# A change to a kernel

A Trainium2 kernel in Tile for eight cores. Each change is traced through the code before it is run; then its result is given, and at the end why.

## The inputs

From the reference program:

~~~python
D_MODEL = 1024
BATCH = 1
SEQ = 512
DEPTH = 1
PLE_DIM = 256
D_FF = 4 * D_MODEL
EPS = 1e-6
RET_HEADS = 4
RET_DK = 128
RET_DV = 256
RET_CHUNK = 128
RET_QK = RET_HEADS * RET_DK
RET_V = RET_HEADS * RET_DV
ATT_PATTERNS = ((128, 1), (512, 4), (2048, 16))
N_GROUPS = len(ATT_PATTERNS)
ATT_HEADS = 4
ATT_HD = 128
ATT_W = ATT_HEADS * ATT_HD
ROPE_THETA = 10000.0
N_BRANCH = 2
IN_SIZES = (RET_QK, RET_QK, RET_V, RET_V,
            N_GROUPS * ATT_W, N_GROUPS * ATT_W, N_GROUPS * ATT_W,
            N_BRANCH * D_MODEL)
D_IN = int(sum(IN_SIZES))
IN_OFFSETS = tuple(int(o) for o in np.cumsum(IN_SIZES)[:-1])
kernel_name = "hybrid_gated_retention_dilated_attn_block"
_drawn_inputs = setup_float32
def setup_float32(seed: int = 0) -> dict:
    key = jax.random.key(0)
    ks = jax.random.split(key, 20)
    f32 = jnp.float32
    def nrm(k, shape, scale):
        return jax.random.normal(k, shape, f32) * scale
    def gain(k, shape):
        return 1.0 + 0.02 * jax.random.normal(k, shape, f32)
    return {
        "x": nrm(ks[0], (BATCH, SEQ, D_MODEL), 1.0),
        "p": nrm(ks[1], (DEPTH, BATCH, SEQ, PLE_DIM), 1.0),
        "w_in": nrm(ks[2], (DEPTH, D_MODEL, D_IN), D_MODEL ** -0.5),
        "b_gate": nrm(ks[3], (DEPTH, N_BRANCH * D_MODEL), 0.01),
        "g_mix": gain(ks[4], (DEPTH, D_MODEL)),
        "q_gain": gain(ks[5], (DEPTH, N_GROUPS, ATT_HD)),
        "k_gain": gain(ks[6], (DEPTH, N_GROUPS, ATT_HD)),
        "ret_gn": gain(ks[7], (DEPTH, RET_V)),
        "w_ret_out": nrm(ks[8], (DEPTH, RET_V, D_MODEL), RET_V ** -0.5),
        "w_att_out": nrm(ks[9], (DEPTH, ATT_W, D_MODEL), ATT_W ** -0.5),
        "w_o": nrm(ks[10], (DEPTH, D_MODEL, D_MODEL), D_MODEL ** -0.5),
        "g_mlp": gain(ks[11], (DEPTH, D_MODEL)),
        "w_up": nrm(ks[12], (DEPTH, D_MODEL, D_FF), D_MODEL ** -0.5),
        "w_down": nrm(ks[13], (DEPTH, D_FF, D_MODEL), D_FF ** -0.5),
        "g_ple": gain(ks[14], (DEPTH, D_MODEL)),
        "w_ple_proj": nrm(ks[15], (DEPTH, PLE_DIM, D_MODEL), PLE_DIM ** -0.5),
        "w_ple_gate": nrm(ks[16], (DEPTH, D_MODEL, D_MODEL), D_MODEL ** -0.5),
    }
def setup_float32(seed=0):
    import zlib
    import numpy as np
    out = dict(_drawn_inputs(seed))
    spreads = {}
    factors = {'b_gate': 28.29,
     'g_mix': 4.202,
     'q_gain': 39.781,
     'k_gain': 39.525,
     'ret_gn': 21.755,
     'g_mlp': 12.223,
     'g_ple': 200.0,
     'p': 8.0,
     'w_ple_proj': 8.0,
     'w_ple_gate': 8.0}
    for name, (base, spread) in spreads.items():
        noise = np.random.default_rng([zlib.crc32(name.encode()), seed]).standard_normal(out[name].shape)
        drawn = base * np.exp(spread * noise) if base else spread * noise
        out[name] = __import__('jax').numpy.asarray(drawn.astype(out[name].dtype))
    for name, factor in factors.items():
        out[name] = (out[name] * factor).astype(out[name].dtype)
    return out
def setup_inputs():
    return {k: jnp.asarray(v).astype(jnp.bfloat16) for k, v in setup_float32(0).items()}
~~~

## The kernel

This version passes the check below.

~~~python
import numpy as np
import concourse.bass as bass
from concourse import mybir
import concourse.tile as tile
BF = mybir.dt.bfloat16
F32 = mybir.dt.float32
A = mybir.ActivationFunctionType
OP = mybir.AluOpType
G8 = [list(range(8))]
EPS = 1e-6
def input_shard_spec():
    eight = ("core_a", "core_b", "hbm")
    return {
        "w_up": (None, None, eight),
        "w_down": (None, eight, None),
    }
def _slots(par):
    return [par, par + 2, 1 - par, 3 - par]
def _tables():
    import ml_dtypes
    bf = ml_dtypes.bfloat16
    t = np.arange(128)
    att_f = 10000.0 ** (-np.arange(0, 128, 2, dtype=np.float32) / 128)
    ret_f = (1.0 / (10000.0 ** np.linspace(0.0, 1.0, 64, dtype=np.float32))).astype(np.float32)
    rope = np.zeros((2, 128, 2, 4, 128), np.float32)
    masks = np.zeros((2, 128, 2, 6, 128), np.float32)
    MI = ((0, 1, 3, 1, 4, 5), (2, 0, 2, 3, 4, 5))
    rmask = np.zeros((2, 128, 4, 128), np.float32)
    gam = np.zeros((8, 128, 6), np.float32)
    x = t[:, None] - t[None, :]
    for par in range(2):
        sl = _slots(par)
        for s, r in enumerate(sl):
            pos = (4 * t + r).astype(np.float32)
            for i, f in enumerate((att_f, ret_f)):
                ang = (pos[:, None] * f[None, :].astype(np.float32)).astype(np.float64)
                c, sn = np.cos(ang), np.sin(ang)
                rope[par, :, i, s] = np.concatenate([c, sn], 1)
        kinds = []
        for delta in (0, -1, 1, 2 * par - 1):
            d = 4 * x + delta
            kinds.append(np.where((d >= 0) & (d <= 128), 0, -1e30))
        kinds.append(np.where(x >= 0, 0, -1e30))
        kinds.append(np.where((x >= 0) & (x % 4 == 0), 0, -1e30))
        for b in range(2):
            for i in range(6):
                masks[par, :, b, i] = kinds[MI[b][i]]
        for i, delta in enumerate((-1, 0, 2 * par - 1, 0)):
            rmask[par, :, i] = (4 * x + delta >= 0).T
        for h in range(4):
            lg = np.log1p(-np.exp2(-5.0 - h))
            for b in range(2):
                gam[2 * h + par, :, b] = np.exp(lg * (4 * t + sl[b]))
            for s in range(4):
                gam[2 * h + par, :, 2 + s] = np.exp(-lg * (4 * t + sl[s])) * 128 ** -0.5
    return (rope.reshape(2, 128, -1), masks.reshape(2, 128, -1).astype(bf),
            rmask.reshape(2, 128, -1).astype(bf), gam)
def kernel(tc, ins, outs):
    nc = tc.nc
    out = outs[0]
    rope_np, mask_np, rmask_np, gam_np = _tables()
    rope_d = nc.inline_tensor(rope_np, name="rope_tab")
    mask_d = nc.inline_tensor(mask_np, name="mask_tab")
    rmask_d = nc.inline_tensor(rmask_np, name="rmask_tab")
    gam_d = nc.inline_tensor(gam_np, name="gam_tab")
    import ml_dtypes
    ident_d = nc.inline_tensor(np.eye(128, dtype=np.float32).astype(ml_dtypes.bfloat16), name="ident_tab")
    pid = nc.sync.partition_id()
    par = nc.sync.snap(pid % 2)
    hd = nc.sync.snap(pid // 2)
    from contextlib import ExitStack
    with ExitStack() as ctx:
        pool = ctx.enter_context(tc.sbuf_pool(name="main", bufs=1))
        wk = ctx.enter_context(tc.sbuf_pool(name="wk", bufs=3))
        psp = ctx.enter_context(tc.psum_pool(name="ps", bufs=1))
        def T(shape, dt, name, tag=None):
            return pool.tile(shape, dt, name=name, tag=tag or name)
        rot_ = {"z": 0, "t": 0}
        def zps(name="z"):
            rot_["z"] = (rot_["z"] + 1) % 4
            return psp.tile([128, 512], F32, name=name, tag="z%d" % rot_["z"], bufs=1)
        def tps(name="tp"):
            rot_["t"] ^= 1
            return psp.tile([128, 8, 128], BF, name=name, tag="tb" if rot_["t"] else "ta", bufs=1)
        def sps(name="s"):
            return psp.tile([128, 1024], F32, name=name, tag="s", bufs=1)
        ld = nc.sync.dma_start
        x = ins["x"][0]
        w_in = ins["w_in"][0].rearrange("(k p) n -> p k n", p=128)
        ident = T([128, 128], BF, "ident")
        nc.scalar.dma_start(out=ident[:], in_=ident_d[:, :])
        nc.scalar.preload_act_table_set("natural_log_exp_and_others")
        vecs = T([26, 128], BF, "vecs")
        nc.scalar.dma_start(out=vecs[0:8, :], in_=ins["g_mix"].rearrange("o (c p) -> (o c) p", p=128))
        nc.scalar.dma_start(out=vecs[8:16, :], in_=ins["g_mlp"].rearrange("o (c p) -> (o c) p", p=128))
        nc.scalar.dma_start(out=vecs[16:24, :], in_=ins["g_ple"].rearrange("o (c p) -> (o c) p", p=128))
        gains = T([128, 2, 3, 128], BF, "gains")
        xall = T([128, 4, 1024], BF, "xall", "R1")
        xs = [xall[:, s, :] for s in range(4)]
        xv = x.rearrange("(t r) d -> t r d", r=4)
        resid = [par, par + 2, 1 - par, 3 - par]
        def ld_x(s):
            ld(out=xs[s], in_=xv[:, bass.ds(resid[s], 1), :].rearrange("t o d -> t (o d)"))
        wQ = T([128, 8, 1024], BF, "wQ", "R2")
        wV = T([128, 8, 384], BF, "wV")
        wRVG = T([128, 8, 512], BF, "wRVG", "R3")
        wG = T([128, 8, 256], BF, "wG")
        def ldw(tile_, j, base, width=128, reg=None):
            reg = hd if reg is None else reg
            ld(out=tile_[:, :, j:j + width], in_=w_in[:, :, bass.ds(reg * width + base, width)])
        AQ, AK, AV, GL = 3072, 4608, 6144, 7680
        rope = T([128, 2, 4, 128], F32, "rope", "R4")
        def ld_rope(i):
            ld(out=rope[:, i].rearrange("p s c -> p (s c)"),
               in_=rope_d[bass.ds(par, 1), :, i * 512:(i + 1) * 512].rearrange("o p f -> p (o f)"))
        gam = T([128, 6], F32, "gam")
        mask = T([128, 2, 6, 128], BF, "mask")
        rm4 = T([128, 4, 128], BF, "rm4")
        gnb = T([128, 256], BF, "gnb")
        bg = ins["b_gate"].rearrange("o (c p) -> (o c) p", p=128)
        ld(out=vecs[24:26, :], in_=bg[bass.ds(pid * 2, 2), :])
        ld_x(0)
        ld_x(1)
        ldw(wQ, 0, AK)
        ld_x(2)
        ld_x(3)
        ldw(wRVG, 0, 1024, 256)
        ld_rope(0)
        for a, nm in ((1, "k_gain"), (0, "q_gain")):
            ld(out=gains[:, a].rearrange("p g c -> p (g c)"),
               in_=ins[nm].rearrange("o g c -> o (g c)").broadcast_to([128, 384]))
        ldw(wQ, 128, AQ)
        ldw(wQ, 256, AQ + 512)
        ldw(wQ, 384, AK + 512)
        ldw(wQ, 512, AQ + 1024)
        ldw(wQ, 640, AK + 1024)
        ldw(wQ, 768, 512)
        ld_rope(1)
        ld(out=gam[:], in_=gam_d[bass.ds(pid, 1), :, :].rearrange("o p f -> p (o f)"))
        ldw(wQ, 896, 0)
        ldw(wV, 0, AV)
        ld(out=mask[:].rearrange("p b m c -> p (b m c)"), in_=mask_d[bass.ds(par, 1), :, :].rearrange("o p f -> p (o f)"))
        ldw(wV, 128, AV + 512)
        ldw(wV, 256, AV + 1024)
        ld(out=rm4[:].rearrange("p m c -> p (m c)"), in_=rmask_d[bass.ds(par, 1), :, :].rearrange("o p f -> p (o f)"))
        ldw(wRVG, 256, 2048, 256)
        ld(out=gnb[:], in_=ins["ret_gn"][0:1, bass.ds(hd * 256, 256)].broadcast_to([128, 256]))
        ldw(wG, 0, GL, 256, pid)
        xo = T([64, 1024], BF, "xo")
        po = T([64, 256], BF, "po")
        ld(out=xo[:], in_=x[bass.ds(pid * 64, 64), :])
        ld(out=po[:], in_=ins["p"][0, 0][bass.ds(pid * 64, 64), :])
        wro = T([128, 8, 1024], BF, "wro")
        wao = T([128, 4, 1024], BF, "wao")
        wo = T([128, 8, 1024], BF, "wo")
        wup = T([128, 8, 512], BF, "wup")
        wdn = T([128, 4, 1024], BF, "wdn")
        def ldbig(tile_, src, n):
            v = src.rearrange("(k p) n -> p k n", p=128)
            for k in range(0, n, 2):
                ld(out=tile_[:, k:k + 2, :], in_=v[:, k:k + 2, :])
        ldbig(wro, ins["w_ret_out"][0], 8)
        ldbig(wao, ins["w_att_out"][0], 4)
        ldbig(wo, ins["w_o"][0], 4)
        epst = T([128, 1], F32, "epst")
        nc.vector.memset(epst[:], EPS)
        fill = T([128, 512], BF, "fill")
        nc.vector.memset(fill[:], 0.0)
        mhalf = T([128, 2], F32, "mhalf")
        nc.vector.memset(mhalf[:], -0.5)
        ones = T([128, 128], BF, "ones")
        nc.vector.memset(ones[:], 1.0)
        onesf = T([128, 128], F32, "onesf")
        nc.vector.memset(onesf[:], 1.0)
        nl128 = T([128, 1], F32, "nl128")
        nc.vector.memset(nl128[:], -float(np.log(128.0)))
        identf = T([128, 128], F32, "identf")
        st = T([128, 64], F32, "st")
        def rsq(dst, src, n):
            nc.scalar.activation(dst, src, A.Ln, scale=1.0 / n, bias=epst[:])
            return nc.scalar.activation(dst, dst, A.Exp, scale=-0.5)
        def warm(n, after=None):
            w = sps("warm")
            with (tc.issue_after(after.ins) if after is not None else ExitStack()):
                for i in range(n):
                    nc.tensor.matmul(w[:, 0:512], fill[:, 0:128], fill[:], start=True, stop=True)
        warm(7)
        gmv = T([128, 26], F32, "gmv")
        gm, vec = gmv[:, 0:8], gmv[:, 8:26]
        hT = T([128, 8, 512], BF, "hT", "R5")
        lnm = T([128, 4], F32, "lnm")
        lnr = T([128, 4], F32, "lnr")
        rho = T([128, 4], F32, "rho")
        rho2 = T([128, 4], F32, "rho2")
        rhoh = T([128, 4], F32, "rhoh")
        gamr = T([128, 6], F32, "gamr")
        ss = T([128, 4, 8], F32, "ss")
        rr = T([128, 4, 8], F32, "rr")
        qkT = T([128, 6, 2, 128], BF, "qkT")
        k0T = T([128, 2, 128], BF, "k0T")
        rT = T([128, 6, 128], BF, "rT")
        v = T([128, 4, 3, 128], BF, "v")
        rv = T([128, 4, 256], BF, "rv")
        sg = T([128, 2, 256], F32, "sg")
        rhob = T([128, 512], F32, "rhob")
        RST = T([128, 4, 256], BF, "RST")
        yo = T([128, 2, 3, 128], BF, "yo")
        my = T([128, 4], F32, "my")
        nb = T([128, 2], F32, "nb")
        send = T([128, 8, 224], BF, "send")
        gain_of = [gains[:, 1, 0, :], gains[:, 0, 0, :], gains[:, 0, 1, :], gains[:, 1, 1, :], gains[:, 0, 2, :], gains[:, 1, 2, :]]
        w2 = lambda ap: ap.rearrange("p (u c) -> p u c", u=2)
        u2 = lambda ap: ap.rearrange("p j (u c) -> p j u c", u=2)
        SC = 128 ** -0.5
        H = {}
        tasks = {}
        def task(eng, name, dur, deps, fn, *args):
            assert name not in tasks, name
            tasks[name] = (eng, dur, deps.split(), lambda: fn(*args))
        def bank(key, tag, shape=(128, 512), dt=F32):
            H[key] = psp.tile(list(shape), dt, name=key, tag=tag, bufs=1)
            return H[key]
        load = dict(x0=3.8, x1=4.6, k0=6.1, x2=6.8, x3=7.6, rv=9.2, ropeA=10.0, gains=10.6, q0=12.0, q1=13.5, k1=14.9, q2=16.4,
                    k2=17.9, rk=19.3, ropeR=20.1, gam=20.2, rq=21.6, va=23.0, mask=23.6, vb=25.1, vc=26.5, rm=26.9, rg=28.5,
                    gn=28.7, gn2=28.8, G=30.4, xo=30.9)
        def f_vt0():
            vt = bank("vt0", "ta", (128, 8, 128), BF)
            nc.tensor.transpose(vt[:, 0, 0:26], vecs[:], ident[0:26, 0:26])
        def f_tx(s):
            tp = bank("tx%d" % s, "tb" if s % 2 else "ta", (128, 8, 128), BF)
            for k in range(8):
                nc.tensor.transpose(tp[:, k, :], xs[s][:, k * 128:(k + 1) * 128], ident[:])
        def f_ev(s):
            nc.vector.tensor_tensor(hT[:, :, s * 128:(s + 1) * 128], H["tx%d" % s][:],
                                    gm.unsqueeze(2).broadcast_to([128, 8, 128]), op=OP.mult)
        def f_sq(s):
            junk = wk.tile([128, 1024], BF, name="junk", tag="junk", bufs=1)
            nc.scalar.activation(junk[:], xs[s], A.Square, accum_out=st[:, s:s + 1])
        def f_rho():
            nc.scalar.activation(lnm[:], st[:, 0:4], A.Ln, scale=1.0 / 1024, bias=epst[:])
            nc.scalar.activation(rho[:], lnm[:], A.Exp, scale=-0.5)
            nc.scalar.activation(rho2[:], lnm[:], A.Exp, scale=-1.0, bias=nl128[:])
        def f_gamr():
            nc.gpsimd.tensor_tensor(gamr[:, 0:2], gam[:, 0:2], rho[:, 0:2], op=OP.mult)
            nc.gpsimd.tensor_tensor(gamr[:, 2:6], gam[:, 2:6], rho[:], op=OP.mult)
        task("PE", "vt0", .1, "", f_vt0)
        task("DVE", "gm", .1, "vt0", lambda: nc.vector.tensor_copy(gmv[:], H["vt0"][:, 0, 0:26]))
        for s in range(4):
            task("PE", "tx%d" % s, .5, "x%d %s" % (s, "gm" if s == 0 else "" if s == 1 else "ev%d" % (s - 2)), f_tx, s)
            task("DVE", "ev%d" % s, 1.15, "tx%d gm" % s, f_ev, s)
            task("ACT", "sq%d" % s, 1.06, "x%d" % s, f_sq, s)
        task("ACT", "rho", .5, "sq0 sq1 sq2 sq3", f_rho)
        task("POOL", "lnr", .2, "rho", lambda: nc.gpsimd.tensor_scalar_mul(lnr[:], lnm[:], -0.5))
        task("POOL", "rhoh", .2, "rho", lambda: nc.gpsimd.tensor_scalar_mul(rhoh[:], rho[:], 0.5))
        task("POOL", "gamr", .35, "rho gam", f_gamr)
        task("POOL", "identf", .25, "", lambda: nc.gpsimd.tensor_copy(identf[:], ident[:]))
        def f_mm(key, tag, shape, zc, s, w, c0, n):
            z = H[key] if key in H else bank(key, tag, shape)
            for k in range(8):
                nc.tensor.matmul(z[:, zc:zc + n], hT[:, k, s * 128:(s + 1) * 128], w[:, k, c0:c0 + n],
                                 start=(k == 0), stop=(k == 7))
        def zmm(name, key, tag, zc, s, ld_name, w, c0, n, deps="", shape=(128, 512)):
            task("PE", name, .53 * n / 128, "ev%d %s %s" % (s, ld_name, deps), f_mm, key, tag, shape, zc, s, w, c0, n)
        zmm("k0_2", "K23", "z2", 0, 2, "k0", wQ, 0, 128)
        zmm("k0_3", "K23", "z2", 128, 3, "k0", wQ, 0, 128, "k0_2")
        for s in range(2):
            a, t = "A%d" % s, "z%d" % s
            zmm("k0_%d" % s, a, t, 0, s, "k0", wQ, 0, 128)
            zmm("q0_%d" % s, a, t, 128, s, "q0", wQ, 128, 128, "k0_%d" % s)
            zmm("q1_%d" % s, a, t, 256, s, "q1", wQ, 256, 128, "q0_%d" % s)
            a, t = "A%d" % (s + 2), "z%d" % (3 - s)
            zmm("k1_%d" % s, a, t, 0, s, "k1", wQ, 384, 128, "" if s == 0 else "st_K23")
            zmm("q2_%d" % s, a, t, 128, s, "q2", wQ, 512, 128, "k1_%d" % s)
            zmm("k2_%d" % s, a, t, 256, s, "k2", wQ, 640, 128, "q2_%d" % s)
        for s in (2, 3, 0, 1):
            zmm("rv_%d" % s, "RV", "s", s * 256, s, "rv", wRVG, 0, 256, "rv_2" if s != 2 else "", (128, 1024))
        def f_rvout(s):
            nc.scalar.activation(rv[:, s, :], H["RV"][:, s * 256:s * 256 + 256], A.Copy, scale=rho[:, s:s + 1])
        for s in range(4):
            o = s ^ 1
            task("ACT", "rvo%d" % s, .37, "rv_%d rv_%d rho" % (s, o), f_rvout, s)
        for s in (0, 1, 2, 3):
            zmm("rk_%d" % s, "R", "s", s * 128, s, "rk", wQ, 768, 128, "rvo0 rvo1 rvo2 rvo3" if s == 0 else "rk_0", (128, 1024))
        for s in (0, 1):
            zmm("rq_%d" % s, "R", "s", 512 + s * 128, s, "rq", wQ, 896, 128, "rk_0", (128, 1024))
        for s in (0, 1):
            a, t = "V%d" % s, "z%d" % s
            zmm("va_%d" % s, a, t, 0, s, "va", wV, 0, 128, "st_A%d" % s)
            zmm("va_%d" % (s + 2), a, t, 384, s + 2, "va", wV, 0, 128, "va_%d" % s)
            zmm("vb_%d" % s, a, t, 128, s, "vb", wV, 128, 128, "va_%d" % s)
            zmm("vc_%d" % s, a, t, 256, s, "vc", wV, 256, 128, "vb_%d" % s)
        def f_vout(s):
            z = H["V%d" % (s % 2)]
            c, n = (0, 3) if s < 2 else (384, 1)
            nc.scalar.activation(v[:, s, 0:n, :].rearrange("p g c -> p (g c)"), z[:, c:c + n * 128], A.Copy, scale=rho[:, s:s + 1])
        for s in range(4):
            task("ACT", "vo%d" % s, .47 if s < 2 else .26, "vc_%d va_%d rho" % (s % 2, s % 2 + 2), f_vout, s)
        last = {}
        def group(key, parts, zdeps, tag, tdep, outs_):
            n = len(parts)
            def sq():
                for i, (s, j) in enumerate(parts):
                    junk = wk.tile([128, 128], BF, name="junk2", tag="junk", bufs=1)
                    nc.scalar.activation(junk[:], H[key][:, i * 128:(i + 1) * 128], A.Square, accum_out=ss[:, s, j:j + 1])
            def rs():
                segs = [(parts[0][0], parts[0][1], n)] if n == 3 else [(s, j, 1) for s, j in parts]
                for s, j, m in segs:
                    c = rr[:, s, j:j + m]
                    nc.scalar.activation(c, ss[:, s, j:j + m], A.Ln, scale=rho2[:, s:s + 1], bias=epst[:])
                for s, j, m in segs:
                    c = rr[:, s, j:j + m]
                    last["norm"] = nc.scalar.activation(c, c, A.Exp, scale=-0.5, bias=lnr[:, s:s + 1])
            def stt():
                qn = H["qn" + key] = wk.tile([128, 3, 128], F32, name="qn", bufs=2)
                for i, (s, j) in enumerate(parts):
                    nc.vector.scalar_tensor_tensor(qn[:, i, :], H[key][:, i * 128:(i + 1) * 128], rr[:, s, j:j + 1], gain_of[j],
                                                   op0=OP.mult, op1=OP.mult)
            if n == 3:
                s = parts[0][0]
                tab = lambda c: rope[:, 0, s, c:c + 64].unsqueeze(1).unsqueeze(1).broadcast_to([128, n, 2, 64])
            else:
                tab = lambda c: rope[:, 0, 2:4, c:c + 64].unsqueeze(2).broadcast_to([128, 2, 2, 64])
            def t12():
                for nm, c in (("t1", 0), ("t2", 64)):
                    t = H[nm + key] = wk.tile([128, 3, 128], F32, name=nm, bufs=2)
                    nc.vector.tensor_tensor(u2(t[:, 0:n, :]), u2(H["qn" + key][:, 0:n, :]), tab(c), op=OP.mult)
            def rot():
                t1, t2 = H["t1" + key], H["t2" + key]
                qk = H["qk" + key] = wk.tile([128, 3, 128], BF, name="qk", bufs=2)
                nc.gpsimd.tensor_tensor(qk[:, 0:n, 0:64], t1[:, 0:n, 0:64], t2[:, 0:n, 64:128], op=OP.subtract)
                nc.gpsimd.tensor_tensor(qk[:, 0:n, 64:128], t1[:, 0:n, 64:128], t2[:, 0:n, 0:64], op=OP.add)
            def tr():
                tp = bank("tr" + key, tag, (128, 8, 128), BF)
                for i in range(n):
                    nc.tensor.transpose(tp[:, i, :], H["qk" + key][:, i, :], ident[:])
            def ev():
                nc.scalar.copy(outs_, H["tr" + key][:, 0:n, :])
            task("ACT", "sq_" + key, .26 * n, zdeps, sq)
            task("ACT", "rs_" + key, .47 if n == 3 else .9, "lnr rho sq_" + key, rs)
            task("DVE", "st_" + key, .265 * n + .12, "gains rs_" + key, stt)
            task("DVE", "t12_" + key, .31 * n + .1, "ropeA st_" + key, t12)
            task("POOL", "rot_" + key, .36 * n + .1, "t12_" + key, rot)
            task("PE", "tr_" + key, .067 * n, "rot_%s %s" % (key, tdep), tr)
            task("ACT", "ev_" + key, .37, "tr_" + key, ev)
        group("K23", [(2, 0), (3, 0)], "k0_2 k0_3", "ta", "ev2", k0T[:])
        group("A0", [(0, 0), (0, 1), (0, 2)], "q1_0", "tb", "ev3", qkT[:, 0:3, 0, :])
        group("A1", [(1, 0), (1, 1), (1, 2)], "q1_1", "ta", "ev_K23", qkT[:, 0:3, 1, :])
        group("A2", [(0, 3), (0, 4), (0, 5)], "k2_0", "tb", "ev_A0", qkT[:, 3:6, 0, :])
        group("A3", [(1, 3), (1, 4), (1, 5)], "k2_1", "ta", "ev_A1", qkT[:, 3:6, 1, :])
        def f_table():
            last["table"] = nc.scalar.preload_act_table_set("exp_and_others")
        task("ACT", "table", 1.3, "rs_K23 rs_A0 rs_A1 rs_A2 rs_A3", f_table)
        def f_rst(i):
            s, g = (i, 2 + i) if i < 4 else (i - 4, i - 4)
            if "t1R" not in H:
                H["t1R"] = wk.tile([128, 6, 128], F32, name="t1R", bufs=1)
                H["t2R"] = wk.tile([128, 6, 128], F32, name="t2R", bufs=1)
            zz = w2(H["R"][:, i * 128:(i + 1) * 128])
            for nm, c in (("t1R", 0), ("t2R", 64)):
                nc.vector.scalar_tensor_tensor(w2(H[nm][:, i, :]), zz, gamr[:, g:g + 1],
                                               rope[:, 1, s, c:c + 64].unsqueeze(1).broadcast_to([128, 2, 64]), op0=OP.mult, op1=OP.mult)
        def f_rrot(a, b):
            t1, t2 = H["t1R"], H["t2R"]
            if "qkR" not in H:
                H["qkR"] = wk.tile([128, 6, 128], BF, name="qkR", bufs=1)
            qk = H["qkR"]
            nc.gpsimd.tensor_tensor(qk[:, a:b, 0:64], t1[:, a:b, 0:64], t2[:, a:b, 64:128], op=OP.subtract)
            nc.gpsimd.tensor_tensor(qk[:, a:b, 64:128], t1[:, a:b, 64:128], t2[:, a:b, 0:64], op=OP.add)
        def f_rtr():
            tp = bank("trR", "tb", (128, 8, 128), BF)
            for i in range(6):
                nc.tensor.transpose(tp[:, i, :], H["qkR"][:, i, :], ident[:])
        for i in range(6):
            task("DVE", "rst%d" % i, .55, "gamr ropeR " + ("rk_0 rk_1 rk_2 rk_3" if i < 4 else "rq_0 rq_1"), f_rst, i)
        task("POOL", "rrotk", 1.4, "rst0 rst1 rst2 rst3", f_rrot, 0, 4)
        task("POOL", "rrotq", .8, "rst4 rst5", f_rrot, 4, 6)
        task("PE", "trR", .4, "rrotk rrotq ev_A2", f_rtr)
        task("ACT", "ev_R", .7, "trR", lambda: nc.scalar.copy(rT[:], H["trR"][:, 0:6, :]))
        def f_RS(h):
            RS = bank("RS%d" % h, "z%d" % (2 + h))
            for i in range(2):
                nc.tensor.matmul(RS[:, i * 256:(i + 1) * 256], rT[:, 2 * h + i, :], rT[:, 4:6, :].rearrange("p b t -> p (b t)"),
                                 start=True, stop=True)
        rmk = [rm4[:, 1:2, :].broadcast_to([128, 2, 128]), rm4[:, 0:2, :], rm4[:, 2:4, :], rm4[:, 0:3:2, :]]
        def f_RST(s):
            nc.vector.tensor_tensor(RST[:, s, :].rearrange("p (b q) -> p b q", b=2),
                                    H["RS%d" % (s // 2)][:, (s % 2) * 256:(s % 2) * 256 + 256].rearrange("p (b q) -> p b q", b=2),
                                    rmk[s], op=OP.mult)
        task("PE", "RS0", .27, "ev_R st_A3", f_RS, 0)
        task("PE", "RS1", .27, "ev_R st_A2", f_RS, 1)
        for s in range(4):
            task("DVE", "RST%d" % s, .36, "rm RS%d" % (s // 2), f_RST, s)
        def f_y():
            y = bank("y", "z3")
            for b in range(2):
                for s in range(4):
                    nc.tensor.matmul(y[:, b * 256:(b + 1) * 256], RST[:, s, b * 128:(b + 1) * 128], rv[:, s, :], start=(s == 0), stop=(s == 3))
        def f_ysq():
            for b in range(2):
                junk = wk.tile([128, 256], BF, name="junk3", tag="junk", bufs=1)
                nc.scalar.activation(junk[:], H["y"][:, b * 256:(b + 1) * 256], A.Square, accum_out=my[:, b:b + 1])
        def f_yr():
            nc.gpsimd.tensor_scalar(my[:, 2:4], my[:, 0:2], 1.0 / 256, EPS, op0=OP.mult, op1=OP.add)
            nc.gpsimd.tensor_tensor(my[:, 2:4], my[:, 2:4], mhalf[:], op=OP.pow)
            nc.gpsimd.tensor_tensor(my[:, 2:4], my[:, 2:4], rhoh[:, 0:2], op=OP.mult)
        def f_yo(b):
            nc.vector.scalar_tensor_tensor(yo[:, b, 1:3, :].rearrange("p f c -> p (f c)"), H["y"][:, b * 256:(b + 1) * 256],
                                           my[:, 2 + b:3 + b], sg[:, b, :], op0=OP.mult, op1=OP.mult)
        task("PE", "y", 1.06, "RST0 RST1 RST2 RST3 rvo0 rvo1 rvo2 rvo3", f_y)
        task("ACT", "ysq", .74, "y", f_ysq)
        task("POOL", "yr", 1.15, "ysq rhoh", f_yr)
        for b in range(2):
            task("DVE", "yo%d" % b, .42, "yr sg%d" % b, f_yo, b)
        for s in range(2):
            zmm("rg_%d" % s, "RG", "z0", s * 256, s, "rg", wRVG, 256, 256, "vo0 vo2 %s" % ("rg_0" if s else ""))
        def f_th(s):
            H["e%d" % s] = wk.tile([128, 256], F32, name="e", bufs=2)
            nc.scalar.activation(H["e%d" % s][:], H["RG"][:, s * 256:(s + 1) * 256], A.Tanh, scale=rhoh[:, s:s + 1])
        def f_si(s):
            e = H["e%d" % s]
            nc.vector.scalar_tensor_tensor(e[:], e[:], 1.0, H["RG"][:, s * 256:(s + 1) * 256], op0=OP.add, op1=OP.mult)
        for s in range(2):
            task("ACT", "th%d" % s, .37, "rg_0 rg_1 rhoh table", f_th, s)
            task("DVE", "si%d" % s, .35, "th%d" % s, f_si, s)
            task("POOL", "sg%d" % s, .65, "gn si%d" % s, lambda s: nc.gpsimd.tensor_tensor(sg[:, s, :], H["e%d" % s][:], gnb[:], op=OP.mult), s)
        def f_S(b):
            S = bank("S%d" % b, "s", (128, 1024))
            blocks = [(qkT[:, 1, b, :], (qkT[:, 0, 0, :], qkT[:, 0, 1, :], k0T[:, 0, :], k0T[:, 1, :])[s]) for s in range(4)]
            blocks.append((qkT[:, 2, b, :], qkT[:, 3, b, :]))
            blocks.append((qkT[:, 4, b, :], qkT[:, 5, b, :]))
            for i, (q, k) in enumerate(blocks):
                nc.tensor.matmul(S[:, i * 128:(i + 1) * 128], q, k, start=True, stop=True)
        def f_add(b):
            Sm = H["Sm%d" % b] = wk.tile([128, 768], F32, name="Sm", tag="t%dR" % (b + 1), bufs=1)
            nc.vector.tensor_tensor(Sm[:], H["S%d" % b][:, 0:768], mask[:, b].rearrange("p i c -> p (i c)"), op=OP.add)
        def f_max(b):
            m = H["m%d" % b] = wk.tile([128, 4], F32, name="m", bufs=2)
            nc.vector.tensor_reduce(m[:, 0:1], H["Sm%d" % b][:], axis=mybir.AxisListType.X, op=OP.max)
            nc.vector.tensor_scalar_mul(m[:, 1:2], m[:, 0:1], -SC)
        def f_exp(b):
            P = H["P%d" % b] = wk.tile([128, 768], BF, name="P", bufs=2)
            m = H["m%d" % b]
            nc.scalar.activation(P[:], H["Sm%d" % b][:], A.Exp, bias=m[:, 1:2], scale=SC, accum_out=m[:, 2:3])
        def f_rcp(b):
            m = H["m%d" % b]
            nc.vector.reciprocal(m[:, 3:4], m[:, 2:3])
        def f_pt(b):
            tp = bank("pt%d" % b, "ta" if b == 0 else "tb", (128, 8, 128), BF)
            for i in range(6):
                nc.tensor.transpose(tp[:, i, :], H["P%d" % b][:, i * 128:(i + 1) * 128], ident[:])
        def f_ptc(b):
            H["PT%d" % b] = wk.tile([128, 6, 128], BF, name="PT", bufs=2)
            nc.vector.tensor_copy(H["PT%d" % b][:], H["pt%d" % b][:, 0:6, :])
        def f_pv(b):
            o = bank("o%d" % b, "z2")
            vs = [v[:, s, 0, :] for s in range(4)] + [v[:, b, 1, :], v[:, b, 2, :]]
            for i in range(6):
                nc.tensor.matmul(o[:, 0:128], H["PT%d" % b][:, i, :], vs[i], start=(i == 0), stop=(i == 5))
        def f_oo(b):
            nc.scalar.activation(yo[:, b, 0, :], H["o%d" % b][:, 0:128], A.Copy, scale=H["m%d" % b][:, 3:4])
        for b in range(2):
            task("PE", "S%d" % b, .4, "ev_K23 ev_A0 ev_A1 ev_A%d %s" % (2 + b, "rst0 rst1 rst2 rst3 rst4 rst5" if b == 0 else "add0"), f_S, b)
            task("DVE", "add%d" % b, .87, "mask S%d rrotk rrotq" % b, f_add, b)
            task("DVE", "max%d" % b, 1.0, "add%d" % b, f_max, b)
            task("ACT", "exp%d" % b, .9, "table max%d" % b, f_exp, b)
            task("DVE", "rcp%d" % b, .08, "exp%d" % b, f_rcp, b)
            task("PE", "pt%d" % b, .4, "exp%d %s" % (b, "ev_A3" if b == 0 else "ev_R"), f_pt, b)
            task("DVE", "ptc%d" % b, .47, "pt%d" % b, f_ptc, b)
            task("PE", "pv%d" % b, .4, "ptc%d vo0 vo1 vo2 vo3 %s" % (b, "RST0 RST1" if b == 0 else "oo0"), f_pv, b)
            task("ACT", "oo%d" % b, .26, "pv%d rcp%d" % (b, b), f_oo, b)
        def f_dg(s):
            H["dg%d" % s] = wk.tile([128, 128], F32, name="dg", bufs=2)
            nc.gpsimd.tensor_scalar_mul(H["dg%d" % s][:], identf[:], rho[:, s:s + 1])
        def f_rps(s):
            z = H["rps"] if s else bank("rps", "z1")
            nc.tensor.matmul(z[:, s * 128:(s + 1) * 128], onesf[:], H["dg%d" % s][:], start=True, stop=True)
        for s in range(4):
            task("POOL", "dg%d" % s, .58, "identf rho " + ("" if s < 2 else "rps%d" % (s - 2)), f_dg, s)
            task("PE", "rps%d" % s, .27, "dg%d vo1 vo3 %s" % (s, "rps0" if s else ""), f_rps, s)
        task("ACT", "rhob", .5, "rps0 rps1 rps2 rps3", lambda: nc.scalar.copy(rhob[:], H["rps"][:]))
        task("POOL", "nb", .2, "gm", lambda: nc.gpsimd.tensor_scalar_mul(nb[:], vec[:, 16:18], 0.5))
        parts = {"a": (0, 0, 512), "b": (1, 0, 256), "c": (1, 256, 256)}
        def f_gmm(nm, tag, shape):
            g, t0, n = parts[nm]
            z = bank("G" + nm, tag, shape)
            for k in range(8):
                nc.tensor.matmul(z[:, 0:n], wG[:, k, g * 128:(g + 1) * 128], hT[:, k, t0:t0 + n], start=(k == 0), stop=(k == 7))
        def f_gx(nm):
            g, t0, n = parts[nm]
            e = H["eg" + nm] = wk.tile([128, 512], F32, name="eg", tag="big", bufs=3)
            nc.vector.tensor_tensor(e[:, 0:n], H["G" + nm][:, 0:n], rhob[:, t0:t0 + n], op=OP.mult)
        def f_gt(nm):
            g, t0, n = parts[nm]
            e = H["eg" + nm]
            last["tanh"] = nc.scalar.activation(e[:, 0:n], e[:, 0:n], A.Tanh, scale=0.5, bias=nb[:, g:g + 1])
        def f_gs(nm):
            g, t0, n = parts[nm]
            o = 96 + 64 * g + t0 // 8
            nc.vector.tensor_scalar(
                send[:, :, o:o + n // 8].rearrange("p S (s t) -> p s S t", t=16),
                H["eg" + nm][:, 0:n].rearrange("p (s S t) -> p s S t", S=8, t=16), 0.5, 0.5, op0=OP.mult, op1=OP.add)
        for nm, tag, shape, dep in (("a", "z1", (128, 512), "rhob"), ("b", "s", (128, 1024), "add1"), ("c", "z0", (128, 512), "si0 si1")):
            n = parts[nm][2] / 512
            task("PE", "G" + nm, 2.1 * n, "G ev0 ev1 ev2 ev3 " + dep, f_gmm, nm, tag, shape)
            task("DVE", "gx" + nm, .07 + .54 * n, "G%s rhob" % nm, f_gx, nm)
            task("ACT", "gt" + nm, .2 + .42 * n, "gx%s nb table" % nm, f_gt, nm)
            task("DVE", "gs" + nm, .07 + .27 * n, "gt" + nm, f_gs, nm)
        def f_pk(nm, tag, parts):
            tp = bank(nm, tag, (128, 8, 128), BF)
            for i, (b, f) in enumerate(parts):
                last["tr"] = nc.tensor.transpose(tp[:, i, :], yo[:, b, f, :], ident[:])
        def f_pc(nm, f0, n):
            nf = n // 2
            for b in range(2):
                nc.vector.tensor_copy(
                    send[:, :, f0 * 32:(f0 + nf) * 32].rearrange("p S (f b t) -> p b f S t", b=2, t=16)[:, b],
                    H[nm][:, b * nf:(b + 1) * nf, :].rearrange("p f (S t) -> p f S t", t=16))
        task("PE", "pko", .14, "oo0 oo1 ptc0", f_pk, "pko", "ta", [(0, 0), (1, 0)])
        task("DVE", "pco", .3, "pko", f_pc, "pko", 0, 2)
        task("PE", "pky", .27, "yo0 yo1 ptc1", f_pk, "pky", "tb", [(0, 1), (0, 2), (1, 1), (1, 2)])
        task("DVE", "pcy", .42, "pky", f_pc, "pky", 1, 4)
        xoT = T([128, 8, 64], BF, "xoT")
        poT = T([128, 2, 64], BF, "poT")
        def f_own(nm, src, n, tag):
            tp = bank(nm, tag, (128, 8, 128), BF)
            for k in range(n):
                nc.tensor.transpose(tp[:, k, 0:64], src[:, k * 128:(k + 1) * 128], ident[0:64, 0:64])
        task("PE", "xot", .27, "xo pco gsa gsb gsc", f_own, "xot", xo, 8, "ta")
        task("DVE", "xotc", .34, "xot", lambda: nc.vector.tensor_copy(xoT[:], H["xot"][:, :, 0:64]))
        task("PE", "pot", .07, "xo pcy gsa gsb gsc", f_own, "pot", po, 2, "tb")
        task("DVE", "potc", .15, "pot", lambda: nc.vector.tensor_copy(poT[:], H["pot"][:, 0:2, 0:64]))
        succ = {n: [] for n in tasks}
        for n, t in tasks.items():
            for d in t[2]:
                if d not in load:
                    succ[d].append(n)
        prio = {}
        def tail(n):
            if n not in prio:
                prio[n] = max([tasks[m][1] + tail(m) + .15 for m in succ[n]] or [0])
            return prio[n]
        free = dict(PE=3.0, DVE=1.0, ACT=2.0, POOL=1.0)
        end = dict(load)
        todo = {n: t for n, t in tasks.items()}
        order = []
        while todo:
            cand = []
            for n, (eng, dur, deps, fn) in todo.items():
                if all(d in end for d in deps):
                    lat = [end[d] + (0 if d in load else .2 if tasks[d][0] == "PE" else .06 if tasks[d][0] == eng else .15) for d in deps]
                    cand.append((max([free[eng]] + lat), n))
            t0, n0 = min(cand)
            eng = tasks[n0][0]
            n = max((tail(m), m) for t, m in cand if tasks[m][0] == eng and t <= t0 + .05)[1]
            t = max(t for t, m in cand if m == n)
            end[n] = free[eng] = t + tasks[n][1]
            order.append((t, n))
            del todo[n]
        if 0:
            print("\n".join("%6.2f %s %s" % (t, tasks[n][0], n) for t, n in order))
        ET = mybir.EngineType
        with tc.manual_schedule(engines={ET.PE, ET.DVE, ET.Activation, ET.Pool}):
            for _, n in order:
                tasks[n][3]()
        warm(9, last["tr"])
        rc = T([128, 8, 224], BF, "rc")
        with tc.collective(replica_groups=G8, shared_outs=[rc[:]], sems=1) as cc:
            (sem,) = cc.sems
            n = cc.remote_dma_broadcast_einops(rc[:], send[:], remote_sem=sem, rearrange="R p S f -> S p R f")
            cc.wait_inc(sem, n, acquire=[rc[:]])
        wpg = T([128, 8, 1024], BF, "wpg", "R2")
        wpp = T([128, 2, 1024], BF, "wpp")
        def late(tile_, src, a, b, on):
            nc.gpsimd.tensor_copy(tile_[:, a:b, 0:1], on.unsqueeze(2).broadcast_to([128, b - a, 1]))
            v_ = src.rearrange("(k p) n -> p k n", p=128)
            for k in range(a, b, 2):
                ld(out=tile_[:, k:k + 2, :], in_=v_[:, k:k + 2, :])
        late(wo, ins["w_o"][0], 4, 8, send[:, 0, 0:1])
        late(wup, ins["w_up"][0], 0, 2, rc[:, 0, 0:1])
        x1 = T([128, 8, 64], F32, "x1")
        mix = T([128, 8, 64], BF, "mix")
        ta = T([128, 8, 64], F32, "ta")
        tb = T([128, 8, 64], F32, "tb", "RST")
        sq1 = T([128, 8, 64], BF, "sq1")
        x1g = T([128, 8, 64], BF, "x1g")
        E2 = ((0, 2), (2, 4), (4, 8))
        r2 = T([128, 64], F32, "r2")
        pjs = T([128, 512], F32, "pjs", "rhob")
        def rhs(h, f):
            return rc[:, 2 * h:2 * h + 2, f * 32:(f + 1) * 32]
        def gated(dst, ps, g, R0, R1):
            n = R1 - R0
            gv = rc[:, 4 * g + R0:4 * g + R1, 96:224].rearrange("p R (j q) -> p R j q", j=2)
            d4 = dst[:, 2 * R0:2 * R1, :].rearrange("p (R j) q -> p R j q", j=2)
            p4 = ps[:, 0:n * 128].rearrange("p (R j q) -> p R j q", j=2, q=64)
            nc.vector.tensor_tensor(d4[:, 0::2], p4[:, 0::2], gv[:, 0::2], op=OP.mult)
            for hf in range(2):
                nc.vector.tensor_tensor(d4[:, 1::2, :, hf * 32:hf * 32 + 32], p4[:, 1::2, :, hf * 32:hf * 32 + 32],
                                        gv[:, 1::2, :, (1 - hf) * 32:(1 - hf) * 32 + 32], op=OP.mult)
        nat = lambda ap: ap.rearrange("p (a b t) -> p t b a", a=2, b=2)
        flat = lambda ap: ap.rearrange("p c t -> p (c t)")
        with tc.manual_schedule(engines={ET.PE, ET.DVE, ET.Activation}):
            ab = bank("ab", "z0")
            rb = [bank("rb0", "z1"), bank("rb1", "z2")]
            for ct in range(8):
                for k in range(4):
                    nc.tensor.matmul(ab[:, ct * 64:(ct + 1) * 64], wao[:, k, ct * 128:(ct + 1) * 128], rhs(k, 0), start=(k == 0), stop=(k == 3))
            gated(tb, ab, 1, 0, 4)
            for h in range(2):
                for c in range(4):
                    ct = 4 * h + c
                    for k in range(8):
                        nc.tensor.matmul(rb[h][:, c * 64:(c + 1) * 64], wro[:, k, ct * 128:(ct + 1) * 128], rhs(k // 2, 1 + k % 2),
                                         start=(k == 0), stop=(k == 7))
                gated(ta, rb[h], 0, 2 * h, 2 * h + 2)
                nc.vector.tensor_tensor(mix[:, 4 * h:4 * h + 4], ta[:, 4 * h:4 * h + 4], tb[:, 4 * h:4 * h + 4], op=OP.add)
            wop = [bank("wop0", "z3"), bank("wop1", "z0"), bank("wop2", "s", (128, 1024))]
            for h, (c0, c1) in enumerate(E2):
                nc.tensor.matmul(wop[h][:, 0:(c1 - c0) * 64], ident[:], flat(xoT[:, c0:c1, :]), start=True, stop=False)
            for kh in range(2):
                for h, (c0, c1) in enumerate(E2):
                    for k in range(4 * kh, 4 * kh + 4):
                        for ct in range(c0, c1):
                            nc.tensor.matmul(wop[h][:, (ct - c0) * 64:(ct - c0 + 1) * 64], wo[:, k, ct * 128:(ct + 1) * 128], nat(mix[:, k, :]),
                                             start=False, stop=(k == 7 and ct == c1 - 1))
            for h, (c0, c1) in enumerate(E2):
                n = c1 - c0
                nc.vector.tensor_tensor(x1g[:, c0:c1], wop[h][:, 0:n * 64].rearrange("p (c t) -> p c t", t=64),
                                        vec[:, c0:c1].unsqueeze(2).broadcast_to([128, n, 64]), op=OP.mult)
                nc.scalar.activation(flat(sq1[:, c0:c1, :]), wop[h][:, 0:n * 64], A.Square)
            for h, (c0, c1) in enumerate(E2):
                nc.scalar.copy(flat(x1[:, c0:c1, :]), wop[h][:, 0:(c1 - c0) * 64])
        xga = T([128, 8, 8, 64], BF, "xga", "R1")
        def xgp(c0, c1):
            return xga[:, c0:c1].rearrange("p c r t -> p (c r t)").rearrange("p (r f) -> p r f", r=8)
        with tc.collective(replica_groups=G8, shared_outs=[xga[:]], sems=len(E2)) as cc:
            ns = [cc.remote_dma_broadcast_einops(xgp(c0, c1), flat(x1g[:, c0:c1]), remote_sem=cc.sems[h], repeat="R p f -> S p R f")
                  for h, (c0, c1) in enumerate(E2)]
            for h, (c0, c1) in enumerate(E2):
                cc.wait_inc(cc.sems[h], ns[h], acquire=[xgp(c0, c1)])
        late(wup, ins["w_up"][0], 2, 8, x1g[:, 0, 0:1])
        landed = xga[:, 7, 7, 63:64]
        late(wdn, ins["w_down"][0], 0, 4, landed)
        late(wpp, ins["w_ple_proj"][0], 0, 2, landed)
        late(wpg, ins["w_ple_gate"][0], 0, 8, landed)
        E3 = ((0, 2), (2, 4), (4, 6), (6, 7), (7, 8))
        u = T([128, 4, 512], BF, "u")
        dsa = T([128, 4096], BF, "dsa", "R4")
        dra = T([128, 4096], BF, "dra", "R3")
        def piece(t, i):
            c0, c1 = E3[i]
            return t[:, c0 * 512:c1 * 512].rearrange("p (r f) -> p r f", r=8)
        x2 = T([128, 8, 64], F32, "x2", "sg")
        sq2 = T([128, 8, 64], BF, "sq2")
        x2g = T([128, 8, 64], BF, "x2g")
        rp = T([128, 2], F32, "rp")
        eg = T([128, 512], F32, "egp", "ta")
        ob = T([128, 2, 256], BF, "ob")
        with tc.manual_schedule(engines={ET.PE, ET.DVE, ET.Activation}):
            def warm_mm(n):
                for i in range(n):
                    nc.tensor.matmul(w[:], fill[:, 0:128], fill[:], start=True, stop=True)
            w = bank("w", "ta")
            warm_mm(4)
            sp = bank("sp", "z0")
            for k in range(8):
                nc.tensor.matmul(sp[:, 0:64], ones[:], sq1[:, k, :], start=(k == 0), stop=(k == 7))
            nc.vector.tensor_scalar(r2[:], sp[:, 0:64], 1.0 / 1024, EPS, op0=OP.mult, op1=OP.add)
            nc.vector.reciprocal(r2[:], r2[:])
            warm_mm(3)
            up = [bank("up%d" % f, "z%d" % f) for f in range(4)]
            def xrow(k):
                c0, c1 = next(e for e in E2 if e[0] <= k < e[1])
                return xgp(c0, c1).rearrange("p r (c t) -> p r c t", t=64)[:, :, k - c0, :]
            def up_mm(f, k):
                nc.tensor.matmul(up[f][:], wup[:, k, f * 128:(f + 1) * 128], xrow(k), start=(k == 0), stop=(k == 7))
            for k in range(4):
                for f in range(4):
                    up_mm(f, k)
            for f in range(4):
                for k in range(4, 8):
                    up_mm(f, k)
                rl = wk.tile([128, 512], F32, name="rl", tag="big", bufs=3)
                nc.scalar.activation(rl[:], up[f][:], A.Relu)
                nc.vector.tensor_tensor(u[:, f, :], rl[:], up[f][:], op=OP.mult)
            dn = {}
            def dn_mm(ct, k):
                if k == 0:
                    tag = ("ta", "tb", "s", "z0", "z1", "z2", "z3", "ta")[ct]
                    dn[ct] = bank("dn%d" % ct, tag, (128, 1024) if tag == "s" else (128, 512))
                nc.tensor.matmul(dn[ct][:, 0:512], wdn[:, k, ct * 128:(ct + 1) * 128], u[:, k, :], start=(k == 0), stop=(k == 3))
            def dn_out(ct):
                i, (c0, c1) = next((i, e) for i, e in enumerate(E3) if e[0] <= ct < e[1])
                dst = piece(dsa, i).rearrange("p r (c t) -> p r c t", t=64)[:, :, ct - c0, :]
                src = dn[ct][:, 0:512].rearrange("p (S t) -> p S t", t=64)
                if ct < 6:
                    (nc.vector.tensor_copy if ct % 2 else nc.scalar.copy)(dst, src)
                else:
                    nc.scalar.copy(dst[:, 0:4], src[:, 0:4])
                    nc.vector.tensor_copy(dst[:, 4:8], src[:, 4:8])
            def dsum_mm(i, nm, tag):
                c0, c1 = E3[i]
                if nm not in H:
                    H[nm] = bank(nm, tag, (128, 1024) if tag == "s" else (128, 512))
                    H[nm + "c"] = c0
                o = (c0 - H[nm + "c"]) * 64
                n = (c1 - c0) * 64
                for r in range(8):
                    nc.tensor.matmul(H[nm][:, o:o + n], ident[:], piece(dra, i)[:, r, :], start=(r == 0), stop=(r == 7))
            def dsum_out(nm, c1):
                c0 = H[nm + "c"]
                n = c1 - c0
                t = wk.tile([128, 2, 64], F32, name="tmp", bufs=2)
                nc.vector.tensor_tensor(t[:, 0:n], H[nm][:, 0:n * 64].rearrange("p (c t) -> p c t", t=64),
                                        r2[:].unsqueeze(1).broadcast_to([128, n, 64]), op=OP.mult)
                nc.vector.tensor_tensor(x2[:, c0:c1, :], t[:, 0:n], x1[:, c0:c1, :], op=OP.add)
                nc.scalar.activation(sq2[:, c0:c1, :], x2[:, c0:c1, :], A.Square)
                nc.vector.tensor_tensor(x2g[:, c0:c1, :], x2[:, c0:c1, :], vec[:, 8 + c0:8 + c1].unsqueeze(2).broadcast_to([128, n, 64]), op=OP.mult)
            for ct in range(3):
                for k in range(3):
                    dn_mm(ct, k)
            with tc.collective(replica_groups=G8, shared_outs=[dra[:]], sems=len(E3)) as cc:
                for ct in range(8):
                    if ct == 7:
                        dsum_mm(0, "d0", "tb")
                        dsum_out("d0", 2)
                        dsum_mm(1, "d1", "s")
                        dsum_out("d1", 4)
                    for k in range(3 if ct < 3 else 0, 4):
                        dn_mm(ct, k)
                    dn_out(ct)
                    for i, (c0, c1) in enumerate(E3):
                        if c1 == ct + 1:
                            n = cc.remote_dma_broadcast_einops(piece(dra, i), piece(dsa, i), remote_sem=cc.sems[i], rearrange="R p S f -> S p R f")
                            cc.wait_inc(cc.sems[i], n, acquire=[piece(dra, i)])
            pj = bank("pj", "z3")
            for hf in range(2):
                for k in range(2):
                    nc.tensor.matmul(pj[hf * 64:(hf + 1) * 64, :], poT[:, k, :], wpp[:, k, hf * 512:(hf + 1) * 512],
                                     start=(k == 0), stop=(k == 1), tile_position=(0, hf * 64))
            nc.scalar.activation(pjs[:], pj[:], A.Copy, scale=0.5)
            gp = bank("gp", "z0")
            tpf = bank("tpf", "z1")
            sc = bank("sc", "z2")
            def rest(c0, c1):
                for k in range(c0, c1):
                    for hf in range(2):
                        nc.tensor.matmul(sc[hf * 64:(hf + 1) * 64, 0:1], sq2[:, k, :], ones[:, 0:1], start=(k == 0), stop=(k == 7),
                                         tile_position=(0, hf * 64))
                for k in range(c0, c1):
                    for hf in range(2):
                        nc.tensor.matmul(gp[hf * 64:(hf + 1) * 64, :], x2g[:, k, :], wpg[:, k, hf * 512:(hf + 1) * 512],
                                         start=(k == 0), stop=(k == 7), tile_position=(0, hf * 64))
                for k in range(c0, c1):
                    hf, c = k // 4, k % 4
                    nc.tensor.transpose(tpf[hf * 64:(hf + 1) * 64, c * 128:(c + 1) * 128], x2[:, k, :], identf[:],
                                        tile_position=(0, hf * 64))
            dsum_mm(2, "d2", "tb")
            dsum_out("d2", 6)
            rest(0, 2)
            rest(2, 4)
            dsum_mm(3, "d3", "s")
            dsum_mm(4, "d3", "s")
            dsum_out("d3", 8)
            rest(4, 6)
            rest(6, 8)
            nc.vector.tensor_scalar(rp[:, 0:1], sc[:, 0:1], 4.0 / 1024, 4 * EPS, op0=OP.mult, op1=OP.add)
            nc.gpsimd.tensor_tensor(rp[:, 1:2], rp[:, 0:1], mhalf[:, 0:1], op=OP.pow)
            for h in range(2):
                c = slice(h * 256, h * 256 + 256)
                nc.scalar.activation(eg[:, c], gp[:, c], A.Tanh, scale=rp[:, 1:2])
            for h in range(2):
                c = slice(h * 256, h * 256 + 256)
                nc.vector.scalar_tensor_tensor(eg[:, c], eg[:, c], 1.0, pjs[:, c], op0=OP.add, op1=OP.mult)
                nc.vector.tensor_tensor(ob[:, h], eg[:, c], tpf[:, c], op=OP.add)
        oall = T([128, 2, 8, 256], BF, "oall", "R5")
        with tc.collective(replica_groups=G8, shared_outs=[oall[:]], sems=2) as cc:
            ns = [cc.remote_dma_broadcast_einops(oall[:, h], ob[:, h], remote_sem=cc.sems[h], repeat="R p f -> S p R f") for h in range(2)]
            for h in range(2):
                cc.wait_inc(cc.sems[h], ns[h], acquire=[oall[:, h]])
        ov = out[0].rearrange("(R t) d -> t R d", t=64)
        for h in range(2):
            for hf in range(2):
                (nc.sync if hf else nc.scalar).dma_start(out=ov[:, :, hf * 512 + h * 256:hf * 512 + h * 256 + 256],
                                                         in_=oall[hf * 64:hf * 64 + 64, h])
~~~

## The check

Each version is built for the chip and then run in the instruction-level simulator with its race detector on. The run must end, and the outputs must be finite and agree with the reference within bounds. A version can fail by a data race, a semaphore race, a deadlock, NaN or inf, wrong values, a read of memory that it has not written, or a refusal by the build. The simulator fills memory that was never written with NaN and refuses most reads of bytes that still belong to an earlier tile. Tile gives a tile its slot at its first write; tiles of one tag take their slots in the order in which the code first writes them, while other ready work may be reordered; a deadlock over slots is found when the kernel is built. The race detector takes semaphore waits and drains, with what follows from them, as order. Queue order serves between TensorE's matmuls and transposes, except in the row-tile case below; on another engine it does not order a compute instruction's write after an earlier compute instruction's read, whatever the distance. It also counts as data races, when nothing orders them, two engines on one PSUM bank and 32-partition quadrant, reads included; two matmuls from different row tiles of one tiling mode into one bank and quadrant; and two Pool instructions in which different Q7 cores both read or both write the same 16 partitions, the cores being counted from each operand's start partition. A wait on an engine's compute instruction covers its earlier compute instructions. Most reads of SBUF or PSUM bytes last written under another tensor's name are refused, padding included.

## Change 1, to the kernel above

~~~diff
--- before.py
+++ after.py
@@ -2,6 +2,7 @@
 import concourse.bass as bass
 from concourse import mybir
 import concourse.tile as tile
+from concourse.replica_groups import get_cc_xor_peer_info
 BF = mybir.dt.bfloat16
 F32 = mybir.dt.float32
 A = mybir.ActivationFunctionType
@@ -643,6 +644,7 @@
         late(wdn, ins["w_down"][0], 0, 4, landed)
         late(wpp, ins["w_ple_proj"][0], 0, 2, landed)
         late(wpg, ins["w_ple_gate"][0], 0, 8, landed)
+        oall = T([128, 2, 8, 256], BF, "oall", "R5")
         E3 = ((0, 2), (2, 4), (4, 6), (6, 7), (7, 8))
         u = T([128, 4, 512], BF, "u")
         dsa = T([128, 4096], BF, "dsa", "R4")
@@ -655,7 +657,6 @@
         x2g = T([128, 8, 64], BF, "x2g")
         rp = T([128, 2], F32, "rp")
         eg = T([128, 512], F32, "egp", "ta")
-        ob = T([128, 2, 256], BF, "ob")
         with tc.manual_schedule(engines={ET.PE, ET.DVE, ET.Activation}):
             def warm_mm(n):
                 for i in range(n):
@@ -772,14 +773,23 @@
             for h in range(2):
                 c = slice(h * 256, h * 256 + 256)
                 nc.vector.scalar_tensor_tensor(eg[:, c], eg[:, c], 1.0, pjs[:, c], op0=OP.add, op1=OP.mult)
-                nc.vector.tensor_tensor(ob[:, h], eg[:, c], tpf[:, c], op=OP.add)
-        oall = T([128, 2, 8, 256], BF, "oall", "R5")
-        with tc.collective(replica_groups=G8, shared_outs=[oall[:]], sems=2) as cc:
-            ns = [cc.remote_dma_broadcast_einops(oall[:, h], ob[:, h], remote_sem=cc.sems[h], repeat="R p f -> S p R f") for h in range(2)]
-            for h in range(2):
-                cc.wait_inc(cc.sems[h], ns[h], acquire=[oall[:, h]])
+                nc.vector.tensor_tensor(oall[:, h, 0], eg[:, c], tpf[:, c], op=OP.add)
         ov = out[0].rearrange("(R t) d -> t R d", t=64)
-        for h in range(2):
-            for hf in range(2):
-                (nc.sync if hf else nc.scalar).dma_start(out=ov[:, :, hf * 512 + h * 256:hf * 512 + h * 256 + 256],
-                                                         in_=oall[hf * 64:hf * 64 + 64, h])
+        with tc.collective(replica_groups=G8, shared_outs=[oall[:, :, 1:8]], sems=2) as cc:
+            for arm in tc.SwitchCoreId([ET.Pool, ET.SP, ET.Activation]):
+                rank = arm.logical % 8
+                if rank:
+                    to = get_cc_xor_peer_info(arm.logical, rank, node_id_4=arm.node_id_4)
+                    for h in range(2):
+                        cc.remote_dma(oall[:, h, rank], oall[:, h, 0], remote_sem=cc.sems[h], pid=to.peer_pid,
+                                      routing_id=to.peer_routing_id, dma_engine_mask=to.peer_dma_mask)
+                else:
+                    cc.wait_entry_barrier(synchronizes=[oall[:, :, 1:8]])
+                    cores = [get_cc_xor_peer_info(arm.logical + r, r, node_id_4=arm.node_id_4) for r in range(1, 8)]
+                    n = sum(bin(c.peer_dma_mask).count("1") for c in cores)
+                    for h in range(2):
+                        cc.wait_inc(cc.sems[h], n, acquire=[oall[:, h, 1:8]])
+                        for hf in range(2):
+                            eng = nc.sync if hf else nc.scalar
+                            eng.dma_start(out=ov[:, :, hf * 512 + h * 256:hf * 512 + h * 256 + 256],
+                                          in_=oall[hf * 64:hf * 64 + 64, h])
~~~

### Trace

1. Hunks in order.
 - An import adds `get_cc_xor_peer_info`.
 - `oall`, [128, 2, 8, 256] BF in tag "R5", is now declared before the last `manual_schedule` block.
 - `ob` is dropped.
 - The last DVE addition now writes `oall[:, h, 0]`.
 - The closing broadcast with two semaphores and its four stores on every core become a `tc.SwitchCoreId` over Pool, SP and Activation. Seven ranks each send slot 0 to one core; that core waits and stores.

2. The tag. "R5" has one slot and was held by `hT = T([128, 8, 512], BF, "hT", "R5")`. `hT` takes 8 * 512 * 2 = 8192 bytes per partition, and `oall` takes 2 * 8 * 256 * 2 = 8192, so the slot does not grow. Dropping `ob` frees 2 * 256 * 2 = 1024 bytes, so space only shrinks.

3. Does the earlier declaration cause a slot deadlock? The first write of `oall` in the code is now `nc.vector.tensor_tensor(oall[:, h, 0], ...)` with h = 0. The last readers of `hT` are the gate matmuls in `f_gmm`. They feed `gx`, `gt`, `gs` and then `send`, which the first exchange carries. Everything in the last block depends on data that came after that exchange, so the release of `hT` waits on nothing later. No cycle forms.

4. The DVE operand. `oall[:, h, 0]` is [128, 256] with unit inner step in SBUF, at byte offset 0 for h = 0 and 8 * 256 * 2 = 4096 for h = 1. Input `eg[:, c]` is [128, 256] F32 in SBUF and `tpf[:, c]` is the only PSUM input. The output shape is the one `ob[:, h]` had. All operands start at partition 0. The instruction is legal, and the values equal those formerly put in `ob`.

5. Who else touches slot 0? Remote destinations are `oall[:, h, rank]` with rank 1 to 7, as `if rank:` excludes 0. On the receiving core the DVE writes slot 0 and the peers write slots 1 to 7. In bytes for h = 0 these are 0 to 511 against 512 to 4095. They do not overlap.

6. Addressing, run by hand.
 - Logical 1: rank 1, peer 1 xor 1 = 0, destination `oall[:, h, 1]`.
 - Logical 4: rank 4, peer 4 xor 4 = 0, slot 4.
 - Logical 7: rank 7, peer 0, slot 7.

 Every sender targets logical 0 and a slot of its own. The code of `get_cc_xor_peer_info` is not printed; its name and arguments carry the xor reading. The slot has one address on all cores, because every core runs the same allocation.

7. Does slot order match the token order? `out[0].rearrange("(R t) d -> t R d", t=64)` puts slot R at tokens 64R to 64R + 63. Core `pid` produced tokens from `x[bass.ds(pid * 64, 64), :]`. With `pid` equal to the logical number within eight, slot R holds core R's rows, and slot 0 is core 0's own. Columns: partitions `hf * 64` to `hf * 64 + 63`, part h, go to `hf * 512 + h * 256`, unchanged.

8. Semaphore counts. The receiver computes `n = sum(bin(c.peer_dma_mask).count("1") for c in cores)` over r = 1 to 7 with `get_cc_xor_peer_info(arm.logical + r, r, ...)`. For logical 0 that asks for cores 1 to 7 with xor r, the same pairs that the senders ask for. Each sender passes `dma_engine_mask=to.peer_dma_mask`, so the sum has one unit per engine in each sender's mask. The DMA page says that participating engines each post +1 after their data. Whether a remote DMA posts exactly one per mask bit is in the builder, not printed. If so, the total is met exactly when all seven transfers have landed.

9. Can one half satisfy the other half's wait? Half 0 uses `cc.sems[0]` and half 1 uses `cc.sems[1]`. Each wait asks for the sum from all seven senders, and no sender posts twice on one semaphore. A partial set falls below n whatever the order of arrival. The warning in the Trainium skill's DMA page about two transfers sharing a count concerns waits for part of the total; here the wait is for the whole.

10. Are remote writes held until the receiver's region is ready? The collective names `shared_outs=[oall[:, :, 1:8]]`, and the receiving arm, which sends nothing, calls `cc.wait_entry_barrier(synchronizes=[oall[:, :, 1:8]])`. The senders' barrier is left to `remote_dma`; its code is not printed. Independently, old `hT` readers on core 0 finished before core 0's `send` left, and every peer's final values depend on that `send` through `rc`. So a peer cannot reach its remote write while core 0 still reads `hT`.

11. Source ordering. `cc.remote_dma(oall[:, h, rank], oall[:, h, 0], ...)` reads slot 0, written by DVE under the same name in the same program. That is an ordinary tracked read after write across engines, so the dependence brings a wait. Nothing rewrites slot 0 afterwards, so no later write can race with the outgoing read.

12. The stores. `cc.wait_inc(cc.sems[h], n, acquire=[oall[:, h, 1:8]])` precedes the stores of that h in the same arm, and the stores read `oall[hf * 64:hf * 64 + 64, h]`, slots 0 to 7. Slots 1 to 7 are covered by the acquire and slot 0 by the DVE dependence. The issuing engines SP and Activation are both in the switch list, as is Pool. The four stores write disjoint column ranges: 0, 512, 256 and 768, each 256 wide. No unwritten byte is read.

13. Removed waits. The other seven cores no longer wait for arrivals and no longer read slots 1 to 7; nothing there needs them. Could a sender block? It needs core 0's readiness signal, and core 0 reaches the collective without needing any closing data. All earlier exchanges still run on all eight cores, so no partner is missing there.

14. The output on the other cores. Previously each core stored all of `out`; now only the rank 0 arm does, with `arm.logical % 8` equal to 0. If the check read `out` from another core, it would meet memory never written, hence NaN. The printed lines do not say which cores' copies are compared. The statement speaks of "the outputs" without a per-core count, and the old kernel's eight full stores are consistent with replicated copies. This stays open and is the main doubt.

15. Names in scope. `ET` is set before the first manual block, and `ov` is now set before the collective. `ob` has no remaining reader. Loop variable `c` in the generator for `n` is local to it.

16. Weighing. No ordering, slot, count or shape fault follows from the printed lines. The riskiest new access is the read of `oall[hf * 64:hf * 64 + 64, h]` after remote writes by seven peers; it is closed by `cc.wait_inc(cc.sems[h], n, acquire=[oall[:, h, 1:8]])`, with n formed from the senders' own masks. The remaining risks are the unwritten output on seven cores, which would show as NaN, and unseen builder checks on the switch. The forecast is that the version passes.

Verdict before the run: it passes the check (chance of passing: 70 in 100).

### Result

The version passed the check.

## Why change 1 passed

A near version read memory that it had not written, or went out of bounds:

~~~text
concourse.bass_interp.WorkerFailure: Worker process crashed during simulation: 2 (exit code 1), 3 (exit code 1), 4 (exit code 1), 5 (exit code 1), 6 (exit code 1), 7 (exit code 1), 8 (exit code 1)
Worker 2 raised RuntimeError: Attempt to read data for sbuf tensor oall_1145 (id: 138) accessed memory that's potentially conflicting with
- hT_190 (line 78, id: 35)
(The other workers' errors are in this exception's `raised`, and on stderr.)
~~~

From that version to this one (the hunks that bear on the fault; 2 others are left out):

~~~diff
--- before.py
+++ after.py
@@ -775,22 +775,21 @@
                 nc.vector.scalar_tensor_tensor(eg[:, c], eg[:, c], 1.0, pjs[:, c], op0=OP.add, op1=OP.mult)
                 nc.vector.tensor_tensor(oall[:, h, 0], eg[:, c], tpf[:, c], op=OP.add)
-        oc = ((0, 256), (256, 512))
-        with tc.collective(replica_groups=G8, shared_outs=[oall[:]], sems=len(oc)) as cc:
-            for arm in tc.SwitchCoreId([ET.Pool]):
+        ov = out[0].rearrange("(R t) d -> t R d", t=64)
+        with tc.collective(replica_groups=G8, shared_outs=[oall[:, :, 1:8]], sems=2) as cc:
+            for arm in tc.SwitchCoreId([ET.Pool, ET.SP, ET.Activation]):
                 rank = arm.logical % 8
                 if rank:
                     to = get_cc_xor_peer_info(arm.logical, rank, node_id_4=arm.node_id_4)
-                    for h in range(len(oc)):
+                    for h in range(2):
                         cc.remote_dma(oall[:, h, rank], oall[:, h, 0], remote_sem=cc.sems[h], pid=to.peer_pid,
                                       routing_id=to.peer_routing_id, dma_engine_mask=to.peer_dma_mask)
                 else:
-                    cc.wait_entry_barrier(synchronizes=[oall[:]])
+                    cc.wait_entry_barrier(synchronizes=[oall[:, :, 1:8]])
                     cores = [get_cc_xor_peer_info(arm.logical + r, r, node_id_4=arm.node_id_4) for r in range(1, 8)]
                     n = sum(bin(c.peer_dma_mask).count("1") for c in cores)
-                    for h in range(len(oc)):
-                        cc.wait_inc(cc.sems[h], n, acquire=[oall[:, h]])
-        ov = out[0].rearrange("(R t) d -> t R d", t=64)
-        for h in range(2):
-            for hf in range(2):
-                (nc.sync if hf else nc.scalar).dma_start(out=ov[:, :, hf * 512 + h * 256:hf * 512 + h * 256 + 256],
-                                                         in_=oall[hf * 64:hf * 64 + 64, h])
+                    for h in range(2):
+                        cc.wait_inc(cc.sems[h], n, acquire=[oall[:, h, 1:8]])
+                        for hf in range(2):
+                            eng = nc.sync if hf else nc.scalar
+                            eng.dma_start(out=ov[:, :, hf * 512 + h * 256:hf * 512 + h * 256 + 256],
+                                          in_=oall[hf * 64:hf * 64 + 64, h])
~~~

The weak place is the closing stores, each reading all eight slots through `in_=oall[hf * 64:hf * 64 + 64, h]`. Under the name `oall`, a sending core writes only slot 0, by its own DVE addition. Slots 1 to 7 are filled on one core alone, the rank 0 receiver. Elsewhere those bytes of tag "R5" were last written as `hT`, and the check refuses most reads of bytes last written under another tensor's name. That rule comes from the check's statement.

The near version had the same sends, but its four stores stood after the switch, so every core ran them. Its message fits: workers 2 to 8, seven of them, crashed, and worker 2 read `oall` bytes conflicting with `hT`. The list leaves out worker 1, likely the receiver.

This version puts the stores inside the `else:` arm, so only the receiver reads slots 1 to 7. There `cc.wait_inc(cc.sems[h], n, acquire=[oall[:, h, 1:8]])` executes nothing itself; it makes the stores, later reads of the acquired bytes, wait for the count. Slot 0 is held by the dependence on the DVE write.

In the kernel before the change, the broadcast filled all eight slots on every core, which protected the same stores.

On a chip. No chip run of this version is shown, and a pass in the simulator leaves that open.

The trace in hindsight. The forecast was right, and step 12 decided it: the stores read slots 0 to 7 only where the acquire covers 1 to 7 and the DVE dependence covers 0. Step 5 placed the slots correctly.

One sentence of step 3 is too wide: not everything in the last block depends on data from after the exchange, since the `warm_mm` matmuls read only `fill`. They write no byte of `oall`, so the step's conclusion stands. Recounted: 8192 bytes for each "R5" tensor, 1024 for `ob`, 512 per slot in each half, and four ranges of 256 columns.

Steps 6, 8, 9 and 10 rested partly on builder code not printed: the peer addressing, the increments per mask bit and the senders' barrier. The pass settles in the simulator that the count is met. It also settles step 14: seven cores that store nothing to `out` do not fail this check.

To carry over. When an all-core broadcast becomes a gather to one core, check that every read of the gathered slots moves into the receiving core's arm, because elsewhere those slots still hold the earlier tile of that tag.
